# A change to a kernel

A Trainium2 kernel in Tile. Each change is traced through the code before it is run; then its result is given, and at the end why.

## The inputs

From the reference program:

~~~python
D_MODEL = 1024
BATCH = 1
SEQ = 512
DEPTH = 1
D_FF = 2816
PLE_DIM = 256
HG_HEADS = 4
HG_KDIM = 128
HG_VDIM = 128
HG_FDIM = HG_HEADS * HG_KDIM
HG_WIDTH = HG_HEADS * HG_VDIM
CHUNK = 64
MLA_HEADS = 4
Q_LORA = 256
KV_LORA = 128
NOPE_DIM = 128
ROPE_DIM = 64
V_DIM = 128
QK_DIM = NOPE_DIM + ROPE_DIM
MLA_WIDTH = MLA_HEADS * V_DIM
QBLOCK = 128
ROPE_THETA = 10000.0
MIX_WIDTH = HG_WIDTH + MLA_WIDTH
IN_SIZES = (HG_FDIM, HG_FDIM, HG_WIDTH, HG_WIDTH, Q_LORA, KV_LORA, ROPE_DIM)
IN_WIDTH = sum(IN_SIZES)
EPS = 1e-6
kernel_name = "hymba_hgrn2_mla_macaron_ple"
_drawn_inputs = setup_inputs
def setup_inputs(seed: int = 0) -> dict:
    key = jax.random.key(seed)
    ks = jax.random.split(key, 24)
    def w(k, shape, fan_in):
        return jax.random.normal(k, shape, jnp.float32) * fan_in ** -0.5
    def gain(k, shape):
        return 1.0 + 0.02 * jax.random.normal(k, shape, jnp.float32)
    offsets = jax.random.randint(ks[2], (BATCH, 1), 0, 1024, dtype=jnp.int32)
    positions = offsets + jnp.arange(SEQ, dtype=jnp.int32)[None, :]
    return {
        "x": jax.random.normal(ks[0], (BATCH, SEQ, D_MODEL), jnp.float32),
        "p": jax.random.normal(ks[1], (DEPTH, BATCH, SEQ, PLE_DIM), jnp.float32),
        "positions": positions,
        "ln_ffn1": gain(ks[3], (DEPTH, D_MODEL)),
        "w1_gate": w(ks[4], (DEPTH, D_MODEL, D_FF), D_MODEL),
        "w1_up": w(ks[5], (DEPTH, D_MODEL, D_FF), D_MODEL),
        "w1_down": w(ks[6], (DEPTH, D_FF, D_MODEL), D_FF),
        "ln_mix": gain(ks[7], (DEPTH, D_MODEL)),
        "w_in": w(ks[8], (DEPTH, D_MODEL, IN_WIDTH), D_MODEL),
        "hg_lb_logits": 0.5 * jax.random.normal(ks[9], (DEPTH + 1, HG_FDIM), jnp.float32),
        "hg_out_norm": gain(ks[10], (DEPTH, HG_HEADS, HG_VDIM)),
        "q_a_norm": gain(ks[11], (DEPTH, Q_LORA)),
        "w_q_up": w(ks[12], (DEPTH, Q_LORA, MLA_HEADS * QK_DIM), Q_LORA),
        "kv_a_norm": gain(ks[13], (DEPTH, KV_LORA)),
        "w_kv_up": w(ks[14], (DEPTH, KV_LORA, MLA_HEADS * (NOPE_DIM + V_DIM)), KV_LORA),
        "w_out": w(ks[15], (DEPTH, MIX_WIDTH, D_MODEL), MIX_WIDTH),
        "ln_ffn2": gain(ks[16], (DEPTH, D_MODEL)),
        "w2_gate": w(ks[17], (DEPTH, D_MODEL, D_FF), D_MODEL),
        "w2_up": w(ks[18], (DEPTH, D_MODEL, D_FF), D_MODEL),
        "w2_down": w(ks[19], (DEPTH, D_FF, D_MODEL), D_FF),
        "ln_ple": gain(ks[20], (DEPTH, D_MODEL)),
        "w_ple_gate": w(ks[21], (DEPTH, D_MODEL, D_MODEL), D_MODEL),
        "w_ple_proj": w(ks[22], (DEPTH, PLE_DIM, D_MODEL), PLE_DIM),
        "ln_final": gain(ks[23], (D_MODEL,)),
    }
def setup_inputs(seed=0):
    import zlib
    import numpy as np
    out = dict(_drawn_inputs(seed))
    spreads = {}
    factors = {'ln_ffn1': 6.205,
     'ln_mix': 3.751,
     'hg_out_norm': 23.882,
     'q_a_norm': 8.0,
     'kv_a_norm': 8.0,
     'ln_ffn2': 21.571,
     'ln_ple': 200.0,
     'ln_final': 24.603,
     'w_ple_gate': 30.568,
     'p': 8.0,
     'w_ple_proj': 8.0}
    for name, (base, spread) in spreads.items():
        noise = np.random.default_rng([zlib.crc32(name.encode()), seed]).standard_normal(out[name].shape)
        drawn = base * np.exp(spread * noise) if base else spread * noise
        out[name] = __import__('jax').numpy.asarray(drawn.astype(out[name].dtype))
    for name, factor in factors.items():
        out[name] = (out[name] * factor).astype(out[name].dtype)
    return out
~~~

## The kernel

This version passes the check below. Parts that the changes do not touch are left out, as marked.

~~~python
from contextlib import ExitStack
import numpy as np
import concourse.bass as bass
import concourse.tile as tile
from concourse import mybir
from concourse._compat import with_exitstack
from concourse.masks import make_identity
F32 = mybir.dt.float32
F32R = mybir.dt.float32r
I32 = mybir.dt.int32
U8 = mybir.dt.uint8
AF = mybir.ActivationFunctionType
ALU = mybir.AluOpType
PSUM = bass.MemoryType.PSUM
P = 128
T = 512
D = 1024
KD = D // P
DFF = 2816
KF = DFF // P
H = 4
EPS = 1e-6
# ... lines 23 to 82 stand in the diff
    wpool = ctx.enter_context(tc.tile_pool(name="w", bufs=1))
# ... lines 84 to 90 stand in the diff
        return f"{s}_{count[0]}"
    def slot(name, dt=F32):
        return slots.tile([P, T], dt, tag="slot", name=nm(name), bufs=NSLOT)
    def tmpt(name, tag="tmp", bufs=4):
        return tmp.tile([P, T], F32, tag=tag, name=nm(name), bufs=bufs)
    def acc(name):
        return ps.tile([P, T], F32, tag="acc", name=nm(name), bufs=3)
    def tps(name):
        return ps.tile([P, T], F32, tag="t", name=nm(name), bufs=3)
    def aslot(name, dt=F32):
        return slots.tile([P, T], dt, tag="a", name=nm(name), bufs=8)
    def aux(name):
        return ps.tile([P, T], F32, tag="aux", name=nm(name), bufs=2)
# ... lines 104 to 113 stand in the diff
    V.tensor_copy(ones_r, ones.broadcast_to([P, P]))
    idle = aux("idle")
    for _ in range(WARM):
        PE.matmul(idle, ones_r, ones_r.unsqueeze(1).broadcast_to([P, 4, P]), start=True, stop=True)
    warm = const.tile([P, 1], F32, name="warm")
    S.activation(warm, ones, AF.Silu)
    ident = const.tile([P, P], F32, name="ident")
    make_identity(nc, ident)
# ... lines 122 to 127 stand in the diff
        PE.matmul(out, a[0], b[0], start=start, stop=False)
        PE.matmul(out, a[0], b[1], start=False, stop=False)
        PE.matmul(out, a[1], b[0], start=False, stop=stop)
    def split(src, hi, lo, g=None):
        if g is None:
            S.activation(hi, src, AF.Copy)
            V.tensor_tensor(lo, src, hi.bitcast(F32), op=ALU.subtract)
        else:
            S.activation(hi, src, AF.Copy, scale=g)
            V.scalar_tensor_tensor(lo, src, g, hi.bitcast(F32), op0=ALU.mult, op1=ALU.subtract)
    def rsqrt_of(ss, n, width):
        v = tmp.tile([P, 16], F32, tag="rv", name=nm("rv"), bufs=2)[:, :n]
        widths = width if isinstance(width, tuple) else (width,)
        for i, wd in enumerate(widths):
            c = slice(i * n // len(widths), (i + 1) * n // len(widths))
            V.tensor_scalar(v[:, c], ss[:, c], 1.0 / wd, EPS, op0=ALU.mult, op1=ALU.add)
        y = tmp.tile([P, 16], F32, tag="ry", name=nm("ry"), bufs=2)[:, :n]
        yi = y.bitcast(I32)
        V.tensor_scalar(yi, v.bitcast(I32), 1, None, op0=ALU.logical_shift_right)
        V.tensor_scalar(yi, yi, -1.0, float(0x5F3759DF), op0=ALU.mult, op1=ALU.add)
        u = tmp.tile([P, 16], F32, tag="ru", name=nm("ru"), bufs=2)[:, :n]
        g = tmp.tile([P, 16], F32, tag="rg", name=nm("rg"), bufs=1)[:, :n]
        V.scalar_tensor_tensor(g, y, -0.5, v, op0=ALU.mult, op1=ALU.mult)
        for i in range(3):
            V.tensor_tensor(u, g, y, op=ALU.mult)
            V.scalar_tensor_tensor(y, u, 1.5, y, op0=ALU.add, op1=ALU.mult)
            if i == 0:
                V.scalar_tensor_tensor(g, u, 1.5, g, op0=ALU.add, op1=ALU.mult)
            elif i == 1:
                V.scalar_tensor_tensor(g, y, -0.5, v, op0=ALU.mult, op1=ALU.mult)
        return y
    def col_sums(sqs, out):
        for j in range(sqs[0].shape[1] // P):
            for i, sq in enumerate(sqs):
                PE.matmul(out[:, j:j + 1], sq[:, j * P:(j + 1) * P], ones,
                          start=(i == 0), stop=(i == len(sqs) - 1))
    def broadcast_ps(r):
        n = r.shape[1]
        hi, lo = (tmp.tile([P, T], F32R, tag="tmp", name=nm("dg"), bufs=4) for _ in range(2))
        V.tensor_tensor(hi[:, :n * P].rearrange("p (j t) -> p j t", j=n),
                        ident.unsqueeze(1).broadcast_to([P, n, P]),
                        r.unsqueeze(2).broadcast_to([P, n, P]), op=ALU.mult)
        for j in range(n):
            c = slice(j * P, (j + 1) * P)
            V.scalar_tensor_tensor(lo[:, c], ident, r[:, j:j + 1], hi[:, c].bitcast(F32), op0=ALU.mult, op1=ALU.subtract)
        b = aux("rbp")
        PE.matmul(b[:, :n * P], ones_r, hi[:, :n * P], start=True, stop=False)
        PE.matmul(b[:, :n * P], ones_r, lo[:, :n * P], start=False, stop=True)
# ... lines 176 to 188 stand in the diff
            if self.sum is None:
                self.sum = tmpt("ssum", tag="ssum", bufs=1)
                S.activation(self.sum, h[k], AF.Square)
            else:
# ... lines 193 to 251 stand in the diff
        nc.gpsimd.dma_start(posi, pos.partition_broadcast(P) if pos.ndim == 1 else pos.broadcast_to([P, T]))
        ang = tmpt("ang", tag="ssum", bufs=1)
        V.tensor_copy(ang, posi)
        V.tensor_scalar(ang, ang, vcol(V_INVF), None, op0=ALU.mult)
        C1 = 6.28125
        C2 = float(np.float32(2 * np.pi - C1))
        C2 = float(np.float32(np.round(C2 * 2 ** 21) / 2 ** 21))
        C3 = float(np.float32(2 * np.pi - C1 - C2))
        MAGIC = 12582912.0
        def sine(shift, name):
            kq = tmpt("kq")
            V.tensor_scalar(kq, ang, float(np.float32(1 / (2 * np.pi))), shift / 4.0, op0=ALU.mult, op1=ALU.add)
            V.tensor_scalar(kq, kq, MAGIC, None, op0=ALU.add)
            V.tensor_scalar(kq, kq, MAGIC, None, op0=ALU.subtract)
            r = tmpt("kr")
            V.scalar_tensor_tensor(r, kq, -C1, ang, op0=ALU.mult, op1=ALU.add)
            V.scalar_tensor_tensor(r, kq, -C2, r, op0=ALU.mult, op1=ALU.add)
            V.scalar_tensor_tensor(r, kq, -C3, r, op0=ALU.mult, op1=ALU.add)
            if shift:
                V.tensor_scalar(r, r, float(np.pi / 2), None, op0=ALU.add)
            V.tensor_scalar(r, r, 3.1415925, -3.1415925, op0=ALU.min, op1=ALU.max)
            o = const.tile([P, T], F32, tag=name, name=name)
            S.activation(o, r, AF.Sin)
            return o
        cos = sine(1, "cos")
        sin = sine(0, "sin")
        V.tensor_scalar(sin, sin, vcol(V_SGN), None, op0=ALU.mult)
        tmi = tmpt("tmi").bitcast(I32)[:, :5 * 64].rearrange("p (l t) -> p l t", l=5)
        nc.gpsimd.dma_start(tmi, tmask)
        V.tensor_copy(tm, tmi)
        lb = const.tile([P, H], F32, name="lb")
        oml = const.tile([P, H], F32, name="oml")
        l0, l1 = vec[:, V_LB:V_LB + H], vec[:, V_LB + H:V_LB + 2 * H]
        mx = const.tile([P, H], F32, name="lbm")
        e0 = const.tile([P, H], F32, name="lbe0")
        e1 = const.tile([P, H], F32, name="lbe1")
        V.tensor_tensor(mx, l0, l1, op=ALU.max)
        V.tensor_tensor(e0, l0, mx, op=ALU.subtract)
        V.tensor_tensor(e1, l1, mx, op=ALU.subtract)
        S.activation(e0, e0, AF.Exp)
        S.activation(e1, e1, AF.Exp)
        V.tensor_tensor(mx, e0, e1, op=ALU.add)
        V.reciprocal(mx, mx)
        V.tensor_tensor(lb, e0, mx, op=ALU.mult)
# ... lines 296 to 306 stand in the diff
    nmix = Norm(V_LNM)
    ffn(n1, nmix, first, make_tables)
    cos, sin, lb, oml = (tables[n] for n in ("cos", "sin", "lb", "oml"))
    def project(name, out, n=2):
        u = acc(name)
        for k in range(KD):
            mm3(u, W.next(), nmix.x(k), k == 0, k == KD - 1)
            if k % n == n - 1:
                yield
        out(u)
    fs, ks, qs = [None] * H, [None] * H, [None] * H
    gg, xc = [], []
    rb = rc = None
    def out_f(hd):
        def out(u):
            t = tmpt("ft")
            V.tensor_tensor(t, u, rb, op=ALU.mult)
            f, kk = slot("f"), slot("k")
            S.activation(f, t, AF.Sigmoid)
            S.activation(kk, t, AF.Sigmoid, scale=-1.0)
            V.tensor_scalar(f, f, oml[:, hd:hd + 1], lb[:, hd:hd + 1], op0=ALU.mult, op1=ALU.add)
            V.tensor_scalar(kk, kk, oml[:, hd:hd + 1], None, op0=ALU.mult)
            fs[hd], ks[hd] = f, kk
        return out
    qe = [None] * H
    def out_q(hd):
        def out(u):
            qe[hd] = [slot("qe")[:, :384].rearrange("p (c t) -> p c t", c=2) for _ in range(2)]
            for i, e in enumerate(qe[hd]):
                ts = slice(i * 256, (i + 1) * 256)
                V.tensor_tensor(e[:, :, :P], u[:, ts].rearrange("p (c t) -> p c t", c=2),
                                rb[:, ts].rearrange("p (c t) -> p c t", c=2), op=ALU.mult)
        return out
    def out_g(u):
        t = tmpt("gt")
        V.tensor_tensor(t, u, rb, op=ALU.mult)
        g = slot("gg")
        S.activation(g, t, AF.Silu)
        V.tensor_scalar(g, g, vcol(V_HGN + len(gg)), None, op0=ALU.mult)
        gg.append(g)
    kvs = {}
    def lora():
        us = [acc("uc") for _ in range(3)] + [tps("uc")]
        for k in range(KD):
            w_hi, w_lo = W.next(4)
            for tb in range(4):
                ts = slice(tb * P, (tb + 1) * P)
                mm3(us[tb][:, :448], (nmix.hi[k][:, ts], nmix.lo[k][:, ts]), (w_hi[:, :448], w_lo[:, :448]),
                    k == 0, k == KD - 1)
                if tb % 2:
                    yield
        kr = slot("kr").rearrange("p (j w) -> p j w", j=4)
        cs = [slot("c") for _ in range(4)]
        ss = tmp.tile([P, 8], F32, tag="css", name="css", bufs=1)
        for tb in range(4):
            S.activation(cs[tb][:, :384], us[tb][:, :384], AF.Copy, scale=rc[:, tb:tb + 1])
            S.activation(kr[:, tb, :64], us[tb][:, 384:448], AF.Copy, scale=rc[:, tb:tb + 1])
        for tb in range(4):
            sq = tmpt("sq", tag="sq", bufs=2)
            S.activation(sq[:, :256], cs[tb][:, :256], AF.Square, accum_out=ss[:, tb:tb + 1])
            S.activation(sq[:, 256:384], cs[tb][:, 256:384], AF.Square, accum_out=ss[:, 4 + tb:5 + tb])
        yield
# ... lines 369 to 372 left out
        yield
        for j, gcol in enumerate((V_QAN, V_QAN + 1, V_KVAN)):
            tp = aux("cT")
            for tb in range(4):
                PE.transpose(tp[:, tb * P:(tb + 1) * P], cs[tb][:, j * P:(j + 1) * P], ident)
            hi, lo = slot("ch", F32R), slot("cl", F32R)
            split(tp, hi, lo, vcol(gcol))
            xc.append((hi, lo))
# ... lines 381 to 406 left out
        V.tensor_tensor(out, a, cos, op=ALU.mult)
        V.tensor_tensor(b, b, sin, op=ALU.mult)
        V.tensor_tensor(out, out, b, op=ALU.add)
# ... lines 410 to 414 left out
    pairs = [None, None]
# ... lines 416 to 447 left out
    def level(hd, lv):
# ... lines 449 to 466 left out
        else:
            a5 = ad[hd].rearrange("p (c b two m) -> p c b two m", c=4, two=2, m=m)
            u4 = u[:, :256].rearrange("p (c b m) -> p c b m", c=4, m=m)
            for b in range(64 // m):
                rows = slice(b * 2 * m, b * 2 * m + m)
# ... lines 472 to 488 left out
        for step in [level0] + [lambda hd, lv=lv: level(hd, lv) for lv in range(1, 7)] + [level128, level256]:
# ... lines 490 to 494 left out
        for i, _ in enumerate(main):
            while done * n_main < (i + 1) * n_side and next(side, StopIteration) is not StopIteration:
                done += 1
        for _ in side:
# ... lines 499 to 502 left out
    for _ in project("ufq", held.append):
        pass
    rc = nmix.finish()
    for _ in project("ufq", held.append):
        pass
    rb = row_bcast(rc, "rb")
    out_f(0)(held[0])
    out_q(0)(held[1])
    for _ in proj_fq(1):
# ... lines 512 to 515 left out
        for hd in range(H):
# ... lines 517 to 531 left out
        for hd in range(H):
# ... lines 533 to 551 left out
    def attend(hd):
        pt = [slot("pt") for _ in range(4)]
        ro64 = slice((hd % 2) * 64, (hd % 2) * 64 + 64)
        for i in range(4):
# ... lines 556 to 566 left out
            S.activation(pr[:, :n], s[:, :n], AF.Exp, bias=mxr, scale=QK_SCALE, accum_out=sm)
            V.reciprocal(sm, sm)
            V.tensor_scalar(pr[:, :n], pr[:, :n], sm, None, op0=ALU.mult)
            yield
            tp = aux("tp")
            for j in range(i + 1):
                PE.transpose(tp[:, j * P:(j + 1) * P], pr[:, j * P:(j + 1) * P], ident)
            for j in range(i + 1):
                if j % 2:
                    V.tensor_copy(pt[j][:, qs_], tp[:, j * P:(j + 1) * P])
                else:
                    S.activation(pt[j][:, qs_], tp[:, j * P:(j + 1) * P], AF.Copy)
            yield
        o = aux("om")
        for j in range(4):
            PE.matmul(o[:, j * P:], vm[j][:, hd * P:(hd + 1) * P], pt[j][:, j * P:], start=(j == 0), stop=(j == 3))
        hi, lo = slot("mh", F32R), slot("ml", F32R)
        S.activation(hi, o, AF.Copy)
        V.tensor_tensor(lo, o, hi.bitcast(F32), op=ALU.subtract)
        mla.append((hi, lo))
    vs, hgrn = [], []
    def values():
        pv = [acc("uv") for _ in range(3)] + [tps("uv")]
        for k in range(KD):
            w_hi, w_lo = W.next(4)
            for j in range(4):
                ts = slice(j * P, (j + 1) * P)
                mm3(pv[j], (nmix.hi[k][:, ts], nmix.lo[k][:, ts]), (w_hi, w_lo), k == 0, k == KD - 1)
                if j % 2:
                    yield
        for j in range(4):
            v = slot("v")
            S.activation(v, pv[j], AF.Copy, scale=rc[:, j:j + 1])
            vs.append(v)
    def hgrn_out():
        on = [slot("on") for _ in range(4)]
        for pair in ((0, 1), (2, 3)):
            ss = tmp.tile([P, 8], F32, tag="css", name=nm("oss"), bufs=1)
            os = []
            for n, c in enumerate(pair):
                o = acc("oh")
                os.append(o)
                for hd in range(H):
                    hs = slice(hd * P, (hd + 1) * P)
                    parts = [(c, ad[hd][:, c * P:(c + 1) * P])]
                    if c % 2:
                        parts.append((c - 1, ao1[hd][:, (c // 2) * P:(c // 2 + 1) * P]))
                    if c >= 2:
                        parts += [(s, ao2[hd][:, s * 256 + (c - 2) * P:s * 256 + (c - 1) * P]) for s in range(2)]
                    for i, (s, a) in enumerate(parts):
                        PE.matmul(o[:, hs], a, vs[s][:, hs], start=(i == 0), stop=(i == len(parts) - 1))
                    if hd % 2:
                        yield
                sq = tmpt("osq", tag="sq", bufs=2)
                for hd in range(H):
                    hs = slice(hd * P, (hd + 1) * P)
                    S.activation(sq[:, hs], o[:, hs], AF.Square, accum_out=ss[:, n * H + hd:n * H + hd + 1])
                yield
            r = rsqrt_of(ss, 8, P)
            for n, c in enumerate(pair):
                V.tensor_tensor(on[c].rearrange("p (h v) -> p h v", h=H), os[n].rearrange("p (h v) -> p h v", h=H),
                                r[:, n * H:(n + 1) * H].unsqueeze(2).broadcast_to([P, H, P]), op=ALU.mult)
            yield
        for hd in range(H):
            tp = aux("oT")
            for c in range(4):
                PE.transpose(tp[:, c * P:(c + 1) * P], on[c][:, hd * P:(hd + 1) * P], ident)
            t = tmpt("ot")
            V.tensor_tensor(t, tp, gg[hd], op=ALU.mult)
            hi, lo = slot("mh", F32R), slot("ml", F32R)
            split(t, hi, lo)
            hgrn.append((hi, lo))
            yield
# ... lines 640 to 651 stand in the diff
    for j in range(2):
        praw = aslot("praw")
        nc.sync.dma_start(praw, pT[j * P:(j + 1) * P, :])
        hi, lo = aslot("ph", F32R), aslot("pl", F32R)
        split(praw, hi, lo)
        pp.append((hi, lo))
    gf = [aslot("gf") for _ in range(2)]
    for d in range(2):
        nc.sync.dma_start(gf[d], lnf[:, d * T:(d + 1) * T].broadcast_to([P, T]))
    W.ahead = 1
    wple = [[], []]
    hT = {}
    def w_ple(d, i):
        while len(wple[d]) <= i:
            wple[d].append(W.next(4) if len(wple[0]) < 3 * CH // 4 else W.keep(slot))
        return wple[d][i]
    def transpose_h(d):
        for tb in range(4):
            hT[tb, d] = slot("hT")
            tp = aux("hTp")
            for j in range(4):
                PE.transpose(tp[:, j * P:(j + 1) * P], h[4 * d + j][:, tb * P:(tb + 1) * P], ident)
            if tb % 2:
                V.tensor_copy(hT[tb, d], tp)
            else:
                S.activation(hT[tb, d], tp, AF.Copy)
    sums = {}
    r3 = None
    def gate_h(tb, d, u, pj, step):
        for o in range(0, T, step):
            c = slice(o, o + step)
            t, hc = tmpt("pgt")[:, c], hT[tb, d][:, c]
            S.activation(t, u[:, c], AF.Sigmoid, scale=r3[:, tb:tb + 1])
            V.tensor_tensor(t, pj[:, c], t, op=ALU.mult)
            V.tensor_tensor(hc, hc, t, op=ALU.add)
            sq = tmpt("sq", tag="sq", bufs=2)
            sm = tmp.tile([P, 1], F32, tag="sm", name=nm("sm"), bufs=4)
            S.activation(sq[:, c], hc, AF.Square, accum_out=sm)
            if tb in sums:
                V.tensor_tensor(sm, sm, sums[tb], op=ALU.add)
            sums[tb] = sm
    def final_norm(tb):
        r = rsqrt_of(sums[tb], 1, D)
        rows = slice(tb * P, (tb + 1) * P)
        y = tmpt("y")
        S.activation(y, hT[tb, 0], AF.Copy, scale=r)
        nc.sync.dma_start(out[rows, :T], y)
        y = tmpt("y")
        V.scalar_tensor_tensor(y, hT[tb, 1], r, gf[1], op0=ALU.mult, op1=ALU.mult)
        nc.sync.dma_start(out[rows, T:], y)
    for tbs in ((0, 1), (2,), (3,)):
        for d in range(2):
            us, pjs = [acc("pg") for _ in tbs], [tps("pj") for _ in tbs]
            for k in range(KD):
                if k == 5 and (0, d) not in hT:
                    transpose_h(d)
                for u, tb in zip(us, tbs):
                    x_hi, x_lo = n3.x(k)
                    ts = slice(tb * P, (tb + 1) * P)
                    mm3(u, (x_hi[:, ts], x_lo[:, ts]), w_ple(d, k), k == 0, k == KD - 1)
            for k in range(2):
                for pj, tb in zip(pjs, tbs):
                    ts = slice(tb * P, (tb + 1) * P)
                    mm3(pj, (pp[k][0][:, ts], pp[k][1][:, ts]), w_ple(d, KD + k), k == 0, k == 1)
            if r3 is None:
                r3 = n3.finish()
            for u, pj, tb in zip(us, pjs, tbs):
                gate_h(tb, d, u, pj, T // 2 if tb == 3 and d else T)
                if d == 0:
                    V.tensor_tensor(hT[tb, 0], hT[tb, 0], gf[0], op=ALU.mult)
# ... lines 722 to 792 stand in the diff
    invf = (np.float32(10000.0) ** (-np.arange(half, dtype=np.float32) / np.float32(half))).astype(np.float32)
    sgn = np.r_[-np.ones(half), np.ones(half)].astype(np.float32)
    vecs = np.concatenate([
        cols(a["ln_ffn1"][0]), cols(a["ln_mix"][0]), cols(a["hg_out_norm"][0]), cols(a["q_a_norm"][0]),
        cols(a["kv_a_norm"][0]), cols(a["ln_ffn2"][0]), cols(a["ln_ple"][0]),
        cols(a["hg_lb_logits"][0]), cols(a["hg_lb_logits"][1]),
        np.tile(invf, 4)[:, None], np.tile(sgn, 2)[:, None]], axis=1)
    vecs = np.ascontiguousarray(vecs)
    assert vecs.shape == (P, NVEC)
    i = np.arange(P)
    cmask = np.where(i[None, :] <= i[:, None], 0.0, NEG).astype(np.float32)
    tmask = np.zeros((P, 5, 64), np.int32)
    for lv in range(5):
        m = 1 << lv
        blk = np.arange(64) // m
        tmask[:, lv] = (i[:, None] // (2 * m) == blk[None, :]) & ((i[:, None] // m) % 2 == 0)
    arrays = {
        "xT": np.ascontiguousarray(a["x"][0].T), "pT": np.ascontiguousarray(a["p"][0, 0].T),
# ... lines 811 to 820 stand in the diff
~~~

## The check

Each version is built for the chip and then run in the instruction-level simulator with its race detector on. The run must end, and the outputs must be finite and agree with the reference within bounds. A version can fail by a data race, a semaphore race, a deadlock, NaN or inf, wrong values, a read of memory that it has not written, or a refusal by the build. The simulator fills memory that was never written with NaN and refuses most reads of bytes that still belong to an earlier tile. Tile gives a tile its slot at its first write; tiles of one tag take their slots in the order in which the code first writes them, while other ready work may be reordered; a deadlock over slots is found when the kernel is built. The race detector takes semaphore waits and drains, with what follows from them, as order. Queue order serves between TensorE's matmuls and transposes, except in the row-tile case below; on another engine it does not order a compute instruction's write after an earlier compute instruction's read, whatever the distance. It also counts as data races, when nothing orders them, two engines on one PSUM bank and 32-partition quadrant, reads included; two matmuls from different row tiles of one tiling mode into one bank and quadrant; and two Pool instructions in which different Q7 cores both read or both write the same 16 partitions, the cores being counted from each operand's start partition. A wait on an engine's compute instruction covers its earlier compute instructions. Most reads of SBUF or PSUM bytes last written under another tensor's name are refused, padding included.

## Change 1, to the kernel above

~~~diff
--- before.py
+++ after.py
@@ -23,60 +23,112 @@
 QK_SCALE = 192 ** -0.5
 NEG = -1.0e30
 CH = 8
-RAW = 16
+NRAW = 7
+HT = T // 2
+MO = [0, 4, 1, 5, 2, 6, 3, 7]
 V_LN1, V_LNM, V_HGN, V_QAN, V_KVAN, V_LN2, V_LNP, V_LB, V_INVF, V_SGN = (
     0, 8, 16, 20, 22, 23, 31, 39, 47, 48)
 NVEC = 49
 class WStream:
-    def __init__(self, nc, pool, dram, loads):
+    def __init__(self, nc, pool, dram, items):
         self.nc, self.pool, self.dram = nc, pool, dram
-        self.loads = list(loads)
-        self.raws, self.ready, self.left = [], [], []
-        self.n_load = self.n_piece = 0
+        self.items = list(items)
+        self.ready, self.left, self.half = [], [], None
+        self.n_load = self.n_piece = self.n_form = 0
         self.ahead = 1
-    def load(self):
-        start, n = self.loads.pop(0)
-        t = self.pool.tile([P, RAW * P], F32, tag="wraw", name=f"wraw{self.n_load}", bufs=3)
+        self.groups, self.raws = {}, []
+    def raw(self):
+        t = self.pool.tile([P, CH * P], F32, tag="wraw", name=f"wraw{self.n_load}", bufs=NRAW)
         self.n_load += 1
-        src = self.dram[start * P * P:(start + n) * P * P].rearrange("(p c) -> p c", p=P)
-        self.nc.sync.dma_start(t[:, :n * P], src)
-        self.raws += [(t, o, min(CH, n - o)) for o in range(0, n, CH)]
-    def _piece(self):
-        if not self.raws:
-            self.load()
-        raw, o, n = self.raws.pop(0)
+        return t
+    def source(self, start, n):
+        return self.dram[start * P * P:(start + n) * P * P].rearrange("(p c) -> p c", p=P)
+    def load(self, start, n):
+        t = self.raw()
+        self.nc.sync.dma_start(t[:, :n * P], self.source(start, n))
+        return t
+    def early(self):
+        kind, start, n = self.items[len(self.raws)]
+        assert kind == "p"
+        self.raws.append(self.load(start, n))
+    def _split(self, src, hi, lo):
+        self.nc.scalar.activation(hi, src, AF.Copy)
+        self.nc.vector.tensor_tensor(lo, src, hi.bitcast(F32), op=ALU.subtract)
+    def _pair(self):
         c = self.n_piece
         self.n_piece += 1
-        hi = self.pool.tile([P, CH * P], F32R, tag="whi", name=f"whi{c}", bufs=3)
-        lo = self.pool.tile([P, CH * P], F32R, tag="wlo", name=f"wlo{c}", bufs=3)
-        self._split(raw, o, n, hi, lo)
-        self.ready.append([(hi, lo, o, n) for o in range(n)])
-    def _split(self, raw, o, n, hi, lo):
-        src = raw[:, o * P:(o + n) * P]
-        self.nc.scalar.activation(hi[:, :n * P], src, AF.Copy)
-        self.nc.vector.tensor_tensor(lo[:, :n * P], src, hi[:, :n * P].bitcast(F32), op=ALU.subtract)
+        return (self.pool.tile([P, CH * P], F32R, tag="whi", name=f"whi{c}", bufs=3),
+                self.pool.tile([P, CH * P], F32R, tag="wlo", name=f"wlo{c}", bufs=3))
+    def _plain(self, start, n):
+        t = self.raws.pop(0) if self.raws else self.load(start, n)
+        hi, lo = self._pair()
+        self._split(t[:, :n * P], hi[:, :n * P], lo[:, :n * P])
+        return [(hi, lo, o, n) for o in range(n)]
+    def _form(self, g, what):
+        V = self.nc.vector
+        d = self.groups.setdefault(g, {})
+        q = d.get
+        def quadrant(name):
+            if name not in d:
+                d[name] = self.load(GROUPS[g][name], CH)
+            return d[name]
+        if what == "T1":
+            quadrant("B12"), quadrant("B11")
+            d["T"] = self.raw()
+            V.tensor_tensor(d["T"], q("B12"), q("B11"), op=ALU.subtract)
+            return d["T"]
+        if what == "T2":
+            V.tensor_tensor(d["T"], quadrant("B22"), d["T"], op=ALU.subtract)
+            return d["T"]
+        if what == "T3":
+            V.tensor_tensor(d["B12"], q("B22"), q("B12"), op=ALU.subtract)
+            return d["B12"]
+        if what == "T4":
+            V.tensor_tensor(d["T"], q("B21"), d["T"], op=ALU.subtract)
+            return d["T"]
+        return quadrant(what)
+    def _formed(self, g, what):
+        pass
+    def _piece(self):
+        kind, x, n = self.items.pop(0)
+        if kind == "p":
+            self.ready.append(self._plain(x, n))
+        else:
+            t = self._form(x, n)
+            hi, lo = self._pair()
+            self._split(t, hi, lo)
+            self._formed(x, n)
+            self.ready.append([(hi, lo, o, CH) for o in range(CH)])
     def keep(self, new):
-        if not self.raws:
-            self.load()
-        raw, o, n = self.raws.pop(0)
-        n_now = CH // 2
-        if n > n_now:
-            self.raws.insert(0, (raw, o + n_now, n - n_now))
+        assert not self.left and not self.ready
+        if self.half is None:
+            _, start, n = self.items.pop(0)
+            t = self.load(start, n)
+            src, self.half = t[:, :CH // 2 * P], t[:, CH // 2 * P:]
+        else:
+            src, self.half = self.half, None
         hi, lo = new("kh", F32R), new("kl", F32R)
-        self._split(raw, o, n_now, hi, lo)
+        self._split(src, hi, lo)
         return hi, lo
+    def _fill(self):
+        while len(self.ready) < self.ahead and self.items and self.items[0][0] != "k":
+            self._piece()
     def next(self, n=1):
         if not self.left:
-            while len(self.ready) < self.ahead and (self.raws or self.loads):
-                self._piece()
+            self._fill()
             self.left = self.ready.pop(0)
         hi, lo, o, end = self.left[0]
         assert o + n <= end
         self.left = self.left[n:]
         s = slice(o * P, (o + n) * P)
         return hi[:, s], lo[:, s]
+    def form(self):
+        assert not self.left
+        self._fill()
+        hi, lo, _, _ = self.ready.pop(0)[0]
+        return hi, lo
 @with_exitstack
-def block_kernel(ctx: ExitStack, tc: tile.TileContext, xT, pT, pos, wst, loads, vecs, lnf, cmask, tmask, out):
+def block_kernel(ctx: ExitStack, tc: tile.TileContext, xT, pT, pos, wst, items, vecs, lnf, cmask, tmask, out):
     nc = tc.nc
     V, S, G, PE = nc.vector, nc.scalar, nc.gpsimd, nc.tensor
     const = ctx.enter_context(tc.tile_pool(name="const", bufs=1))
@@ -84,7 +136,7 @@
     slots = ctx.enter_context(tc.tile_pool(name="slots", bufs=1))
     tmp = ctx.enter_context(tc.tile_pool(name="tmp", bufs=1))
     ps = ctx.enter_context(tc.tile_pool(name="ps", bufs=1, space=PSUM))
-    W = WStream(nc, wpool, wst, loads)
+    W = WStream(nc, wpool, wst, items)
     count = [0]
     def nm(s):
         count[0] += 1
@@ -104,10 +156,10 @@
     vec = const.tile([P, NVEC], F32, name="vec")
     h = [const.tile([P, T], F32, tag=f"h{k}", name=f"h{k}") for k in range(KD)]
     nc.sync.dma_start(vec, vecs)
-    for k in range(KD):
+    for i, k in enumerate(MO):
         nc.sync.dma_start(h[k], xT[k * P:(k + 1) * P, :])
-        if k < 4:
-            W.load()
+        if i < 4:
+            W.early()
     ones = const.tile([P, 1], F32, name="ones")
     V.memset(ones, 1.0)
     ones_r = const.tile([P, P], F32R, name="ones_r")
@@ -122,6 +174,8 @@
     cm = const.tile([P, P], F32, name="cm")
     nc.gpsimd.dma_start(cm, cmask)
     tm = const.tile([P, 5, 64], U8, name="tm")
+    vneg = const.tile([P, NVEC], F32, name="vneg")
+    V.tensor_scalar(vneg, vec, -1.0, None, op0=ALU.mult)
     def vcol(c):
         return vec[:, c:c + 1]
     def mm3(out, a, b, start, stop):
@@ -176,13 +230,12 @@
         return b
     class Norm:
         def __init__(self, gcol):
-            self.gcol, self.hi, self.lo, self.sum = gcol, [], [], None
+            self.gcol, self.xs, self.hi, self.lo, self.sum = gcol, {}, {}, {}, None
+            self.s = {}
         def add(self, k, square=True):
-            hi = tmp.tile([P, T], F32R, tag=f"xh{k}", name=nm("xh"), bufs=1)
-            lo = tmp.tile([P, T], F32R, tag=f"xl{k}", name=nm("xl"), bufs=1)
-            split(h[k], hi, lo, vcol(self.gcol + k))
-            self.hi.append(hi)
-            self.lo.append(lo)
+            x = tmp.tile([P, 2, T], F32R, tag=f"x{k}", name=nm("x"), bufs=1)
+            self.xs[k], self.hi[k], self.lo[k] = x, x[:, 0, :], x[:, 1, :]
+            split(h[k], self.hi[k], self.lo[k], vcol(self.gcol + k))
             if square:
                 self.square(k)
         def square(self, k):
@@ -193,59 +246,141 @@
                 sq = tmpt("sq", tag="sq", bufs=2)
                 S.activation(sq, h[k], AF.Square)
                 V.tensor_tensor(self.sum, self.sum, sq, op=ALU.add)
+        def forms(self, k):
+            left, right = slice(0, HT), slice(HT, T)
+            c, c2 = self.gcol + k, self.gcol + k + 4
+            a21 = tmpt("a21", tag="sq", bufs=2)[:, :HT]
+            f = tmp.tile([P, 4, HT], F32, tag="at", name=nm("sf"), bufs=1)
+            S.activation(a21, h[k][:, right], AF.Copy, scale=vcol(c))
+            V.scalar_tensor_tensor(f[:, 0], h[k + 4][:, right], vcol(c2), a21, op0=ALU.mult, op1=ALU.add)
+            V.scalar_tensor_tensor(f[:, 1], h[k][:, left], vneg[:, c:c + 1], f[:, 0], op0=ALU.mult, op1=ALU.add)
+            V.scalar_tensor_tensor(f[:, 2], h[k][:, left], vcol(c), a21, op0=ALU.mult, op1=ALU.subtract)
+            V.scalar_tensor_tensor(f[:, 3], h[k + 4][:, left], vcol(c2), f[:, 1], op0=ALU.mult, op1=ALU.subtract)
+            for i in range(4):
+                t = slot("sx", F32R).rearrange("p (two t) -> p two t", two=2)
+                split(f[:, i], t[:, 0], t[:, 1])
+                self.s[k, i + 1] = t
         def finish(self):
             ss = aux("ss")
             col_sums([self.sum], ss)
             return rsqrt_of(ss[:, :4], 4, D)
         def x(self, k):
             return self.hi[k], self.lo[k]
+        def operand(self, what, k):
+            if what[0] == "S":
+                return self.s[k, int(what[1])]
+            x = self.xs[k if what[2] == "1" else k + 4]
+            return x[:, :, :HT] if what[1] == "1" else x[:, :, HT:]
     def row_bcast(r, tag):
         b = broadcast_ps(r)
         o = tmpt("rb", tag=tag, bufs=1) if tag == "rb" else slot(tag)
         S.activation(o, b, AF.Copy)
         return o
-    def ffn(norm, next_norm, first=(), extra=None):
-        a_hi, a_lo = [], []
-        first = list(first)
-        def product(new):
-            if first:
-                return first.pop(0)
-            u = new("gu")
-            for k in range(KD):
-                mm3(u, W.next(), norm.x(k), k == 0, k == KD - 1)
-            return u
-        waiting = []
-        for f in range(KF):
-            waiting.append((product(acc), product(tps)))
-            if f == 0:
-                r = norm.finish()
-                continue
-            if f == 1:
-                rb = row_bcast(r, "rb")
-            for g, u in waiting:
-                gs = tmpt("gs")
-                V.tensor_tensor(gs, g, rb, op=ALU.mult)
-                S.activation(gs, gs, AF.Silu)
-                if f == KF - 1:
-                    S.activation(warm, gs[:, 0:1], AF.Sigmoid)
-                a = tmpt("a")
-                V.tensor_tensor(a, u, gs, op=ALU.mult)
-                new = aslot if len(a_hi) < 4 else slot
-                hi, lo = new("ah", F32R), new("al", F32R)
-                split(a, hi, lo)
-                a_hi.append(hi)
-                a_lo.append(lo)
-            waiting = []
-            if extra and f == 3:
-                extra()
-        for m in range(KD):
-            d = acc("down")
-            for f in range(KF):
-                mm3(d, W.next(), (a_hi[f], a_lo[f]), f == 0, f == KF - 1)
-            t = tmpt("dt")
-            V.scalar_tensor_tensor(t, d, 0.5, rb, op0=ALU.mult, op1=ALU.mult)
-            V.tensor_tensor(h[m], h[m], t, op=ALU.add)
-            next_norm.add(m)
+    def ffn(norm, next_norm, first=None, extra=None):
+        a_hi, a_lo = {}, {}
+        rb = None
+        def gated(f, tmp_a):
+            new = aslot if f % 12 < 4 else slot
+            hi, lo = new("ah", F32R), new("al", F32R)
+            if len(tmp_a.shape) == 3:
+                split(tmp_a, hi.rearrange("p (two t) -> p two t", two=2), lo.rearrange("p (two t) -> p two t", two=2))
+            else:
+                split(tmp_a, hi, lo)
+            a_hi[f], a_lo[f] = hi, lo
+        def plain_out(f, g, u):
+            gs = tmpt("gs")
+            V.tensor_tensor(gs, g, rb, op=ALU.mult)
+            S.activation(gs, gs, AF.Silu)
+            a = tmpt("a")
+            V.tensor_tensor(a, u, gs, op=ALU.mult)
+            gated(f, a)
+        def product(bank, what, begin=False, end=False):
+            hi, lo = W.form()
+            for i in range(2):
+                o = bank[:, i * HT:(i + 1) * HT]
+                for k in range(4):
+                    c = slice((2 * k + i) * P, (2 * k + i + 1) * P)
+                    x = norm.operand(what, k)
+                    PE.matmul(o.unsqueeze(1).broadcast_to([P, 2, HT]), hi[:, c], x, start=begin and i == 0 and k == 0, stop=False,
+                              skip_group_check=True)
+                    PE.matmul(o, lo[:, c], x[:, 0], start=False, stop=end and i == 1 and k == 3, skip_group_check=True)
+        def by_half(ap):
+            return ap.rearrange("p (i t) -> p i t", i=2)
+        def r_of(half):
+            return rb[:, half * HT:(half + 1) * HT].unsqueeze(1).broadcast_to([P, 2, HT])
+        def start_pair(d):
+            d["c"] = tps("c")
+            product(d["c"], "S1", begin=True)
+            yield
+            d["a"] = acc("a")
+            product(d["a"], "A11", begin=True)
+            d["m1"] = tmpt("m1")
+            S.activation(d["m1"], d["a"], AF.Copy)
+            yield
+        def end_pair(f, d, between):
+            b = tps("b")
+            product(b, "A12", begin=True, end=True)
+            gs1 = tmpt("gs")
+            V.tensor_tensor(gs1, b, d["m1"], op=ALU.add)
+            V.tensor_tensor(by_half(gs1), by_half(gs1), r_of(0), op=ALU.mult)
+            S.activation(gs1, gs1, AF.Silu)
+            product(d["a"], "S2")
+            u2 = slot("u2")
+            S.activation(u2, d["a"], AF.Copy)
+            next(between, None)
+            product(d["a"], "S3")
+            u3 = slot("u3")
+            S.activation(u3, d["a"], AF.Copy)
+            V.tensor_tensor(u3, d["c"], u3, op=ALU.add)
+            next(between, None)
+            product(d["c"], "S4", end=True)
+            V.tensor_tensor(u2, d["c"], u2, op=ALU.add)
+            product(d["a"], "A22", end=True)
+            at = tmp.tile([P, 2, T], F32, tag="at", name=nm("at"), bufs=1)
+            V.tensor_tensor(at[:, 0], u2, gs1, op=ALU.mult)
+            gs2 = tmpt("gs")
+            V.tensor_tensor(by_half(gs2), by_half(d["a"]), r_of(1), op=ALU.mult)
+            S.activation(gs2, gs2, AF.Silu)
+            V.tensor_tensor(at[:, 1], u3, gs2, op=ALU.mult)
+            for i in range(2):
+                gated(f + i, at[:, :, i * HT:(i + 1) * HT])
+        def down(fs, last):
+            for m in range(KD):
+                d = acc("down")
+                for n, f in enumerate(fs):
+                    mm3(d, W.next(), (a_hi[f], a_lo[f]), n == 0, n == len(fs) - 1)
+                    if n in (3, 7):
+                        yield
+                t = tmpt("dt")
+                V.scalar_tensor_tensor(t, d, 0.5, rb, op0=ALU.mult, op1=ALU.mult)
+                V.tensor_tensor(h[m], h[m], t, op=ALU.add)
+                if last:
+                    next_norm.add(m)
+        if first is None:
+            first = [acc("gu"), tps("gu"), acc("gu"), tps("gu")]
+            for k in MO:
+                for u in first:
+                    mm3(u, W.next(), norm.x(k), k == MO[0], k == MO[-1])
+        d = {}
+        begin = start_pair(d)
+        next(begin)
+        r = norm.finish()
+        next(begin)
+        rb = row_bcast(r, "rb")
+        for f in range(2):
+            plain_out(f, first[2 * f], first[2 * f + 1])
+        if extra:
+            extra()
+        second = down(range(12, KF), True)
+        for f in range(2, KF, 2):
+            d_next = {}
+            end_pair(f, d, start_pair(d_next) if f + 2 < KF else second)
+            d = d_next
+            if f == 10:
+                for _ in down(range(12), False):
+                    pass
+        for _ in second:
+            pass
     tables = {}
     def make_tables():
         posi = tmpt("posi").bitcast(I32)
@@ -296,11 +431,13 @@
         V.tensor_scalar(oml, lb, -1.0, 1.0, op0=ALU.mult, op1=ALU.add)
         tables.update(cos=cos, sin=sin, lb=lb, oml=oml)
     n1 = Norm(V_LN1)
-    first = [acc("gu"), tps("gu"), acc("gu")]
-    for k in range(KD):
+    first = [acc("gu"), tps("gu"), acc("gu"), tps("gu")]
+    for k in MO:
         n1.add(k, square=False)
         for u in first:
-            mm3(u, W.next(), n1.x(k), k == 0, k == KD - 1)
+            mm3(u, W.next(), n1.x(k), k == MO[0], k == MO[-1])
+    for k in range(4):
+        n1.forms(k)
     W.ahead = 3
     for k in range(KD):
         n1.square(k)
@@ -640,12 +777,14 @@
     weave(chain(*(attend(hd) for hd in range(H))), 32, chain(values(), hgrn_out()), HG_STEPS)
     mix = mla[:3] + hgrn + mla[3:]
     n2 = Norm(V_LN2)
-    for m in range(KD):
+    for m in MO:
         u = acc("wo")
         for k in range(KD):
             mm3(u, W.next(), mix[k], k == 0, k == KD - 1)
         V.tensor_tensor(h[m], h[m], u, op=ALU.add)
         n2.add(m)
+        if m >= 4:
+            n2.forms(m - 4)
     n3 = Norm(V_LNP)
     ffn(n2, n3)
     pp = []
@@ -722,71 +861,98 @@
                 else:
                     final_norm(tb)
 NSLOT = 36
+SCRATCH = 2048
 WARM = 9
 HG_STEPS = 34
 UP_STEPS = 53
 FQ_STEPS = 16
-def _blocks(w1_gate, w1_up, w1_down, w_in, w_q_up, w_kv_up, w_out, w2_gate, w2_up, w2_down, w_ple_gate, w_ple_proj):
-    out = []
+GROUPS = {}
+PAIRS = KF // 2 - 1
+FORMS = ("T1", "B11", "B21", "T2", "T3", "B22", "T4")
+def _stream(w1_gate, w1_up, w1_down, w_in, w_q_up, w_kv_up, w_out, w2_gate, w2_up, w2_down, w_ple_gate, w_ple_proj):
+    loads, items = [], []
+    place = [0]
+    def load(blocks):
+        loads.append(np.concatenate(blocks, axis=1).reshape(-1))
+        place[0] += len(blocks)
+        return place[0] - len(blocks)
+    def plain(blocks, sizes=(), kind="p"):
+        sizes = list(sizes)
+        while blocks:
+            n = sizes.pop(0) if sizes else min(CH, len(blocks))
+            items.append((kind, load(blocks[:n]), n))
+            blocks = blocks[n:]
     def tiles(w, cols):
-        for k in range(w.shape[0] // P):
-            out.append(w[k * P:(k + 1) * P, cols])
+        return [w[k * P:(k + 1) * P, cols] for k in range(w.shape[0] // P)]
     def col(n):
         return slice(n, n + P)
-    def ffn(g, u, d, first):
-        parts = [(w, f) for f in range(KF) for w in (g, u)]
-        for k in range(KD):
-            for w, f in parts[:first]:
-                out.append(w[k * P:(k + 1) * P, col(f * P)])
-        for w, f in parts[first:]:
-            tiles(w, col(f * P))
-        for m in range(KD):
-            tiles(d, col(m * P))
-    ffn(w1_gate, w1_up, w1_down, 3)
+    def ffn(n, g, u, d, sizes):
+        plain([w[k * P:(k + 1) * P, col(f * P)] for k in MO for f in range(2) for w in (g, u)], sizes)
+        first = n * PAIRS
+        for p in range(PAIRS):
+            GROUPS[first + p] = {
+                name: load([w[k * P:(k + 1) * P, col((2 * p + 2 + i) * P)] for k in rows for i in range(2)])
+                for name, w, rows in (("B11", g, range(4)), ("B12", u, range(4)), ("B21", g, range(4, 8)), ("B22", u, range(4, 8)))}
+        def forms(p, *names):
+            items.extend(("s", first + p, name) for name in names if p < PAIRS)
+        def down(fs):
+            plain([b for m in range(KD) for b in tiles(d[fs[0] * P:(fs[-1] + 1) * P], col(m * P))])
+        forms(0, "T1", "B11")
+        for p in range(PAIRS):
+            forms(p, "B21", "T2")
+            forms(p + 1, "T1")
+            if p == PAIRS - 1:
+                second = [b for m in range(KD) for b in tiles(d[12 * P:], col(m * P))]
+                plain(second[:4])
+            forms(p, "T3")
+            forms(p + 1, "B11")
+            if p == PAIRS - 1:
+                plain(second[4:8])
+            forms(p, "B22", "T4")
+            if p == 4:
+                down(range(12))
+        plain(second[8:])
+    ffn(0, w1_gate, w1_up, w1_down, (4, 4))
+    mix = []
     for hd in range(H):
         for base in (512, 0):
-            tiles(w_in, col(base + hd * P))
+            mix += tiles(w_in, col(base + hd * P))
     for k in range(KD):
         for c in (2048, 2048 + P, 2304):
-            out.append(w_in[k * P:(k + 1) * P, col(c)])
-        out.append(w_in[k * P:(k + 1) * P, np.r_[2432:2496, 2432:2496]])
+            mix.append(w_in[k * P:(k + 1) * P, col(c)])
+        mix.append(w_in[k * P:(k + 1) * P, np.r_[2432:2496, 2432:2496]])
     for hd in range(H):
-        tiles(w_in, col(1536 + hd * P))
+        mix += tiles(w_in, col(1536 + hd * P))
     for hd in range(H):
-        tiles(w_q_up, col(hd * 192))
+        mix += tiles(w_q_up, col(hd * 192))
     for pr in range(2):
         a, b = 2 * pr * 192 + 128, (2 * pr + 1) * 192 + 128
-        tiles(w_q_up, np.r_[a:a + 64, b:b + 64])
+        mix += tiles(w_q_up, np.r_[a:a + 64, b:b + 64])
     for hd in range(H):
-        tiles(w_kv_up, col(hd * 256))
+        mix += tiles(w_kv_up, col(hd * 256))
     for hd in range(H):
-        tiles(w_kv_up, col(hd * 256 + 128))
-    for k in range(KD):
-        for j in range(4):
-            out.append(w_in[k * P:(k + 1) * P, col(1024 + j * P)])
-    for m in range(KD):
-        tiles(np.concatenate([w_out[4 * P:7 * P], w_out[:4 * P], w_out[7 * P:]]), col(m * P))
-    ffn(w2_gate, w2_up, w2_down, 0)
-    for d in range(2):
-        for w in (w_ple_gate, w_ple_proj):
-            for k in range(w.shape[0] // P):
-                for j in range(4):
-                    out.append(w[k * P:(k + 1) * P, col(d * T + j * P)])
-    return out
+        mix += tiles(w_kv_up, col(hd * 256 + 128))
+    assert len(mix) % CH == 4
+    plain(mix[:-4])
+    plain(mix[-4:])
+    plain([w_in[k * P:(k + 1) * P, col(1024 + j * P)] for k in range(KD) for j in range(4)])
+    out = np.concatenate([w_out[4 * P:7 * P], w_out[:4 * P], w_out[7 * P:]])
+    plain([b for m in MO for b in tiles(out, col(m * P))])
+    ffn(1, w2_gate, w2_up, w2_down, ())
+    ple = [w[k * P:(k + 1) * P, col(d * T + j * P)] for d in range(2) for w in (w_ple_gate, w_ple_proj)
+           for k in range(w.shape[0] // P) for j in range(4)]
+    plain(ple[:3 * CH])
+    plain(ple[3 * CH:], kind="k")
+    return np.concatenate(loads), items
 def kernel(x, p, positions, ln_ffn1, w1_gate, w1_up, w1_down, ln_mix, w_in, hg_lb_logits, hg_out_norm,
            q_a_norm, w_q_up, kv_a_norm, w_kv_up, w_out, ln_ffn2, w2_gate, w2_up, w2_down, ln_ple,
            w_ple_gate, w_ple_proj, ln_final):
     import concourse.bacc as bacc
     from concourse.bass_utils import run_bass_kernel_spmd
     a = {k: np.asarray(v) for k, v in locals().items() if k not in ("bacc", "run_bass_kernel_spmd")}
-    blocks = _blocks(a["w1_gate"][0], a["w1_up"][0], a["w1_down"][0], a["w_in"][0], a["w_q_up"][0],
-                     a["w_kv_up"][0], a["w_out"][0], a["w2_gate"][0], a["w2_up"][0], a["w2_down"][0],
-                     a["w_ple_gate"][0], a["w_ple_proj"][0])
-    sizes = [3, 3, 6, 6, 6, 8] + [16] * 31 + [16] * 8 + [12, 8] + [16] * 2 + [16] * 4 + [16] * 33 + [16] * 5
-    starts = np.cumsum([0] + sizes).tolist()
-    assert starts[-1] == len(blocks)
-    loads = list(zip(starts, sizes))
-    wst = np.concatenate([np.concatenate(blocks[i:i + n], axis=1).reshape(-1) for i, n in loads])
+    wst, items = _stream(a["w1_gate"][0], a["w1_up"][0], a["w1_down"][0], a["w_in"][0], a["w_q_up"][0],
+                         a["w_kv_up"][0], a["w_out"][0], a["w2_gate"][0], a["w2_up"][0], a["w2_down"][0],
+                         a["w_ple_gate"][0], a["w_ple_proj"][0])
     def cols(v):
         return np.asarray(v, np.float32).reshape(-1, P).T
     half = 32
@@ -811,10 +977,10 @@
         "pos": np.ascontiguousarray(a["positions"]), "wst": wst, "vecs": vecs, "lnf": a["ln_final"][None], "cmask": cmask,
         "tmask": tmask,
     }
-    nc = bacc.Bacc("TRN2", target_bir_lowering=False, num_devices=1)
+    nc = bacc.Bacc("TRN2", target_bir_lowering=False, num_devices=1, dynamic_dma_scratch_size=SCRATCH)
     ap = {n: nc.dram_tensor(n, v.shape, mybir.dt.from_np(v.dtype), kind="ExternalInput").ap() for n, v in arrays.items()}
     out = nc.dram_tensor("out", (T, D), F32, kind="ExternalOutput").ap()
     with tile.TileContext(nc) as tc:
-        block_kernel(tc, ap["xT"], ap["pT"], ap["pos"], ap["wst"], loads, ap["vecs"], ap["lnf"], ap["cmask"], ap["tmask"], out)
+        block_kernel(tc, ap["xT"], ap["pT"], ap["pos"], ap["wst"], items, ap["vecs"], ap["lnf"], ap["cmask"], ap["tmask"], out)
     r = run_bass_kernel_spmd(nc, [arrays], core_ids=[0])
     return r.results[0]["out"][None]
~~~

### Trace

1. The hunks in order.
 - `WStream`: raw tiles become `[P, CH*P]` with `NRAW = 7`. Items are plain ("p"), formed ("s") or kept ("k"). Tags `wraw`, `whi` and `wlo` are touched.
 - Startup: `h[k]` loads follow `MO`, and four early weight loads go out.
 - `vneg` is added.
 - `Norm`: one `x{k}` tile of `[P,2,T]` replaces `xh`/`xl`. `forms` adds 16 `sx` slots and the tag `at`.
 - `ffn`: seven products per feature pair, in banks `acc` and `t`. The output of the hi product is `o.unsqueeze(1).broadcast_to([P, 2, HT])`.
 - First products: four banks, in `MO` order, then `n1.forms`.
 - Output projection in `MO` order with `n2.forms`.
 - Host: `_stream`, `GROUPS`, `SCRATCH = 2048`.

2. Stream, startup. Sizes `(4, 4)` then 8, 8, 8 give 32 blocks. `early()` indexes `items[len(self.raws)]` for 0 to 3, all of kind "p", and `_plain` pops them in that order. The loop takes 8 × 4 single blocks, ordered k, f, then (g, u). `first[0..3]` is therefore g0, u0, g1, u1, which matches `plain_out(f, first[2 * f], first[2 * f + 1])`. `left` is empty before the first `form()`, so its assert holds.

3. Stream, pairs. The host emits T1, B11; then per p: B21, T2, T1', T3, B11', B22, T4. The kernel consumes S1 (T1), A11 (B11), A12 (B21), S2 (T2), next S1 (T1'), S3 (T3), next A11 (B11'), S4 (B22), A22 (T4). The orders agree. With p = 4 (f = 10), 96 down blocks follow in both. For p = 9, `second[:4]` meets the first `next(between)` (yield at n = 3) and `second[4:8]` the next (n = 7). Those read a_hi[12..19], which exist; 20 and 21 come after. The remaining 72 blocks are nine pieces of 8.

4. Rest of the stream. The mix has 64 + 32 + 32 + 8 + 4 + 4 + 4 = 148 blocks, remainder 4, so the assert holds. The last four are a piece of their own, and the lora `next(4)` calls start at block 64, aligned. The consumers of the last blocks are left out. PLE: 80 blocks, 24 plain (six `next(4)`) and 56 kept in seven items, giving 14 `keep` calls. `len(wple[0]) < 6` sends exactly six to `next`. `_fill` stops at "k", so `ready` and `left` are empty at `keep`. Kept slots 28 plus 8 `hT` make 36 = `NSLOT`.

5. Algebra. `f[:,0]` = A21+A22 (S1), `f[:,1]` = S1−A11, `f[:,2]` = A11−A21, `f[:,3]` = A12−S2. T1 = B12−B11, T2 = B22−T1, T3 = B22−B12, T4 = B21−T2. Bank a holds A11B11, then +S2T2 (`u2`), then +S3T3 (`u3`), then +A22T4, which is the right-half gate. Bank c holds S1T1, added to `u3` for the right-half up; after S4·B22, c + `u2` is the left-half up. b + `m1` is the left-half gate. These are correct Winograd sums. Weight column `2 * k + i` matches `for k in rows for i in range(2)`. `at[:, :, i*HT:...]` lists both token halves of feature f+i, 512 tokens in order.

6. Can `wraw` deadlock? At T1' the live tiles are B12, B21, B22 and T, plus new B12', B11' and T': exactly 7. B11 is released by its own split, which comes earlier. At the last pair there are four live plus one plain tile. At p = 4's down, B12' and T' stay and five rotate. Each split waits on `whi`/`wlo` of pieces whose matmuls were already written. It closes.

7. Slots. Peak at f = 10: 16 `sx` + 12 (f 4..9) + `u2`, `u3` + 4 = 34 of 36. f = 12..15 reuse the 8 `a` slots after the first down pass. During the output projection 16 `mix` plus 16 `sx` is 32. Tag `tmp`: `m1`, `gs1`, next `m1`, `gs2` is four at most, with `m1` dead after `gs1`'s add. It fits.

8. PSUM: 3 `acc`, 3 `t`, 2 `aux` make 8 banks. At the start `first` takes 2+2, c the third `t`, a the third `acc`. Finishing uses `aux`, and `plain_out` frees `first` before b. In the steady state c, b, c' fill `t`; a, a' plus one down bank fill `acc`. No cycle.

9. Space. Added: `wraw` 24576 to 28672 (+4096), `at` +4096, `vneg` about 0.2 KiB. The `x{k}` tiles equal the old pairs. If the scratch falls from 16 KiB to 2 KiB, about 14 KiB is gained, more than the 8.2 KiB added. Does the smaller scratch hurt the Pool DMAs? Only `cm`, `posi` and `tmi` go there, each about 128 runs. The Trainium skill does not give a smaller ring's capacity, but the counts are small.

10. Operands. Each added VectorE instruction has at most one PSUM input (`b` with `m1`, `c` with `u2`/`u3`, `a` with `rb`). All start at partition 0. F32R operands are written as F32R by `split`. `vneg` reads `vec`, which `nc.sync.dma_start(vec, vecs)` wrote whole. `a21` and `at` are written before being read over the same extent. `x{k}` of the next norm is written only after the last pair's products are in the code.

11. Reads in an open group: `S.activation(d["m1"], d["a"], AF.Copy)` reads a bank between products. The PSUM page of the Trainium skill allows a synchronised read of a partial sum in mid-group. Tile orders the engines by bank, and ScalarE/VectorE reads leave the bits alone, so S2 adds onto A11·B11. `skip_group_check=True` is set.

12. The doubled output. Each hi matmul streams x_hi, then x_lo (2 × 256 = 512 columns) into the same 256 columns. Without `start`, the second visit finds the bit set and adds. For i = 1, k = 0 the bits were cleared by the i = 0 start over the whole bank, so the first visit overwrites and the second adds. The question is the i = 0, k = 0 matmul with `start=True`: does the second visit add or overwrite? The PSUM page says `first_mm` clears the bits first, then overwrites. If clearing is done once and elements then follow the bits, the sum is right. If every element of that instruction overwrites, hi·x_hi of one k block is lost and values are wrong. The Trainium skill does not cover an element named twice in one matmul, and no printed line decides it.

13. Weighing. Stream order, slots, banks, space and algebra close. The riskiest access is the repeated-column output in step 12, with its starting matmul the sharpest point. The line nearest to closing it is `start=begin and i == 0 and k == 0`, which clears the bank once and leaves the rest to the written bits. The forecast is a pass. Wrong values from that one instruction are the main alternative, and a build refusal of the zero-step output comes next.

Verdict before the run: it passes the check (chance of passing: 64 in 100).

### Result

The version was refused by the build.

~~~text
AssertionError: Matmult output 0 (c_46_367): the access pattern [[512, 128], [0, 2], [1, 256]] ([step, count] pairs, steps in elements) names some elements more than once. No semaphore wait can go between two writes of one instruction, and bass does not define which of them stays (an accumulating DMA loses additions). Name each element once, or split the instruction into several, each waiting for the one before to complete.
  line 445, in block_kernel: ffn(n1, nmix, first, make_tables)
  line 366, in ffn: next(begin)
  line 313, in start_pair: product(d["c"], "S1", begin=True)
  line 304, in product: PE.matmul(o.unsqueeze(1).broadcast_to([P, 2, HT]), hi[:, c], x, start=begin and i == 0 and k == 0, stop=False,
~~~

## Trying a fix

Step 13 named this refusal, of step 12's doubled output. In `[[512, 128], [0, 2], [1, 256]]`, `[0, 2]` is the `broadcast_to([P, 2, HT])` that names 256 columns twice; `c_46_367` is bank `c` at its first product, "S1". Each half of `x` needs its own matmul, only the first with `start`.

~~~diff
--- before.py
+++ after.py
@@ -302,6 +302,6 @@
                     c = slice((2 * k + i) * P, (2 * k + i + 1) * P)
                     x = norm.operand(what, k)
-                    PE.matmul(o.unsqueeze(1).broadcast_to([P, 2, HT]), hi[:, c], x, start=begin and i == 0 and k == 0, stop=False,
-                              skip_group_check=True)
+                    PE.matmul(o, hi[:, c], x[:, 0], start=begin and i == 0 and k == 0, stop=False, skip_group_check=True)
+                    PE.matmul(o, hi[:, c], x[:, 1], start=False, stop=False, skip_group_check=True)
                     PE.matmul(o, lo[:, c], x[:, 0], start=False, stop=end and i == 1 and k == 3, skip_group_check=True)
         def by_half(ap):
~~~

Every output element is now named once per matmul. The start clears the whole bank, the x_lo matmul adds on set bits, and the right half's first matmul overwrites on clear bits. No tile or byte is added. The refusal came while the code was traced, so slot order, the space total, the 2048-byte DMA scratch and the Winograd rounding are still untested. Steps 6 to 9 close on recount, which favours a pass. Chance of passing: 77 in 100.

The patched version passed the check.

The pass confirms that the doubled output was the fault and that the slot order, banks, space total, 2048-byte scratch and rounding hold in this check; the patched version was not run on a chip. The patch cures the fault and adds no wait. It gives up only the doubled stream: each `product` call now issues 24 matmuls in place of 16. The printed code shows no other repeated output.

## Why change 1 failed

The rule comes from the message: an instruction's output must name each element once, because no semaphore wait can go between two writes of one instruction. The check judges the output pattern, so neither `start` nor the written bits bear on it. Before the change, `mm3` made three matmuls, each with a plain `out`, so every repeated visit to a column was an instruction of its own.

On a chip. The build refuses this version, so no program exists and nothing reaches a chip.

The trace in hindsight. Step 12 found the right line but put the wrong question to it. It asked whether the second visit adds or overwrites, and took addition for granted wherever `start` is false: "the second visit finds the bit set and adds". The PSUM page of the Trainium skill gives that rule for one matmul after another, which is the form that the patched version uses. Step 13 then forecast a pass and ranked "a build refusal of the zero-step output" below wrong values.

Step 10, the operand check, covered VectorE inputs and F32R writers and passed over this output. The printed code shows the difference: the refused `broadcast_to` stands on a written operand, while the earlier kernel's printed broadcasts, such as `ones_r.unsqueeze(1).broadcast_to([P, 4, P])`, stand on inputs. The DMA page of the Trainium skill asks of a DMA's destination "Name each element once" and lets a source repeat; that was a hint, though not a rule for matmuls.

To carry over. When a change gives an instruction an output pattern that names an element more than once, as `broadcast_to` or another zero step does, expect the build to refuse it; for a matmul sum, visit the element again through separate accumulating matmuls instead.
